# Seven-product scheme extended to the second column half in the last MLP piece, with relu-square moved to ScalarE and the closing norm reordered

A Trainium2 kernel in Tile, reviewed for correctness before it was run.

## The reference

~~~python
import jax, jax.numpy as jnp
from jax import lax
import numpy as np
D_MODEL = 2048
BATCH = 1
SEQ = 256
DEPTH = 1
N_META = 16
POOL_WIDTH = D_MODEL // 2
POOL_WINDOWS = (2, 4, 8, 16)
N_POOL_GROUPS = len(POOL_WINDOWS)
POOL_GROUP_DIM = POOL_WIDTH // N_POOL_GROUPS
CONV_WIDTH = D_MODEL // 2
CONV_KERNEL = 31
D_FF = 4 * D_MODEL
IN_COLS = POOL_WIDTH + 2 * CONV_WIDTH + 2 * D_MODEL
RMS_EPS = 1e-6
LN_EPS = 1e-5
kernel_name = "hybrid_pool_conformer_gated_block"
def rms_norm(x, g):
    xf = x.astype(jnp.float32)
    y = xf * lax.rsqrt(jnp.mean(xf * xf, axis=-1, keepdims=True) + RMS_EPS)
    return (y * g.astype(jnp.float32)).astype(x.dtype)
def layer_norm(x, g, b):
    xf = x.astype(jnp.float32)
    mu = jnp.mean(xf, axis=-1, keepdims=True)
    var = jnp.mean(jnp.square(xf - mu), axis=-1, keepdims=True)
    y = (xf - mu) * lax.rsqrt(var + LN_EPS)
    return (y * g.astype(jnp.float32) + b.astype(jnp.float32)).astype(x.dtype)
def causal_multiscale_pool(z, w_grp, scale):
    B, L, _ = z.shape
    zf = z.astype(jnp.float32).reshape(B, L, N_POOL_GROUPS, POOL_GROUP_DIM)
    cs = jnp.cumsum(zf, axis=1)
    pos = jnp.arange(L)
    means = []
    for g, w in enumerate(POOL_WINDOWS):
        csg = cs[:, :, g]
        lag = jnp.pad(csg[:, : L - w], ((0, 0), (w, 0), (0, 0)))
        cnt = jnp.minimum(pos + 1, w).astype(jnp.float32)[None, :, None]
        means.append((csg - lag) / cnt)
    pooled = jnp.stack(means, axis=2)
    d = (pooled - zf).astype(z.dtype)
    y = jnp.einsum('blgc,gcd->blgd', d, w_grp).reshape(B, L, POOL_WIDTH)
    return y * scale
def conformer_conv(v, gate, w_dw, b_dw, ln_g, ln_b):
    a = v * jax.nn.sigmoid(gate)
    c = lax.conv_general_dilated(
        a, w_dw[:, None, :], window_strides=(1,),
        padding=[(CONV_KERNEL - 1, 0)],
        dimension_numbers=('NWC', 'WIO', 'NWC'),
        feature_group_count=CONV_WIDTH) + b_dw
    return jax.nn.silu(layer_norm(c, ln_g, ln_b))
def setup_inputs(seed: int = 0) -> dict:
    key = jax.random.key(seed)
    ks = jax.random.split(key, 24)
    f32 = jnp.float32
    n = lambda k, shape, s: jax.random.normal(k, shape, f32) * s
    gain = lambda k, shape: 1.0 + 0.05 * jax.random.normal(k, shape, f32)
    return {
        "x": jax.random.normal(ks[0], (BATCH, SEQ, D_MODEL), f32),
        "meta": n(ks[1], (N_META, D_MODEL), 1.0),
        "g_pre_mix": gain(ks[2], (DEPTH, D_MODEL)),
        "w_in": n(ks[3], (DEPTH, D_MODEL, IN_COLS), D_MODEL ** -0.5),
        "w_pool_grp": n(ks[4], (DEPTH, N_POOL_GROUPS, POOL_GROUP_DIM, POOL_GROUP_DIM), POOL_GROUP_DIM ** -0.5),
        "pool_scale": gain(ks[5], (DEPTH, POOL_WIDTH)),
        "w_pool_out": n(ks[6], (DEPTH, POOL_WIDTH, D_MODEL), POOL_WIDTH ** -0.5),
        "w_dw": n(ks[7], (DEPTH, CONV_KERNEL, CONV_WIDTH), CONV_KERNEL ** -0.5),
        "b_dw": n(ks[8], (DEPTH, CONV_WIDTH), 0.02),
        "conv_ln_g": gain(ks[9], (DEPTH, CONV_WIDTH)),
        "conv_ln_b": n(ks[10], (DEPTH, CONV_WIDTH), 0.02),
        "w_conv_out": n(ks[11], (DEPTH, CONV_WIDTH, D_MODEL), CONV_WIDTH ** -0.5),
        "w_o": n(ks[12], (DEPTH, D_MODEL, D_MODEL), D_MODEL ** -0.5),
        "g_post_mix": gain(ks[13], (DEPTH, D_MODEL)),
        "g_pre_mlp": gain(ks[14], (DEPTH, D_MODEL)),
        "w_up": n(ks[15], (DEPTH, D_MODEL, D_FF), D_MODEL ** -0.5),
        "w_down": n(ks[16], (DEPTH, D_FF, D_MODEL), D_FF ** -0.5),
        "g_post_mlp": gain(ks[17], (DEPTH, D_MODEL)),
    }
def reference(x, meta, g_pre_mix, w_in, w_pool_grp, pool_scale, w_pool_out,
              w_dw, b_dw, conv_ln_g, conv_ln_b, w_conv_out, w_o, g_post_mix,
              g_pre_mlp, w_up, w_down, g_post_mlp):
    B = x.shape[0]
    meta_b = jnp.broadcast_to(meta[None].astype(x.dtype), (B, N_META, D_MODEL))
    h = jnp.concatenate([meta_b, x], axis=1)
    splits = np.cumsum([POOL_WIDTH, CONV_WIDTH, CONV_WIDTH, D_MODEL]).tolist()
    for l in range(DEPTH):
        u = rms_norm(h, g_pre_mix[l])
        proj = u @ w_in[l]
        z_pool, v_conv, g_conv, gate_a, gate_b = jnp.split(proj, splits, axis=-1)
        y_a = causal_multiscale_pool(z_pool, w_pool_grp[l], pool_scale[l]) @ w_pool_out[l]
        y_b = conformer_conv(v_conv, g_conv, w_dw[l], b_dw[l],
                             conv_ln_g[l], conv_ln_b[l]) @ w_conv_out[l]
        m = jax.nn.sigmoid(gate_a) * y_a + jax.nn.sigmoid(gate_b) * y_b
        h = h + rms_norm(m @ w_o[l], g_post_mix[l])
        u = rms_norm(h, g_pre_mlp[l])
        f = jnp.square(jax.nn.relu(u @ w_up[l])) @ w_down[l]
        h = h + rms_norm(f, g_post_mlp[l])
    return h[:, N_META:]
_drawn_inputs = setup_inputs
def setup_inputs(seed=0):
    import zlib
    import numpy as np
    out = dict(_drawn_inputs(seed))
    spreads = {}
    factors = {'b_dw': 3.682, 'conv_ln_b': 6.905}
    for name, (base, spread) in spreads.items():
        noise = np.random.default_rng([zlib.crc32(name.encode()), seed]).standard_normal(out[name].shape)
        drawn = base * np.exp(spread * noise) if base else spread * noise
        out[name] = __import__('jax').numpy.asarray(drawn.astype(out[name].dtype))
    for name, factor in factors.items():
        out[name] = (out[name] * factor).astype(out[name].dtype)
    return out
~~~

## The kernel before

This version passed the check below.

Parts that the change does not touch are left out, as marked.

~~~python
import heapq
import itertools
from contextlib import ExitStack
import concourse.bass as bass
import concourse.tile as tile
from concourse import mybir
from concourse.masks import make_identity
from concourse._compat import with_exitstack
F32 = mybir.dt.float32
F32R = mybir.dt.float32r
AF = mybir.ActivationFunctionType
ALU = mybir.AluOpType
PSUM = bass.MemoryType.PSUM
P = 128
CK = 4
CW = 512
RMS_EPS = 1e-6
LN_EPS = 1e-5
ADDS_FOR = {"P5": ("B11", "B12"), "P6": ("B11", "B22"), "P7": ("B12", "B22"), "P4": ("B11", "B21"),
            "Q5": ("C11", "C12"), "Q6": ("C11", "C22"), "Q7": ("C12", "C22"), "Q4": ("C11", "C21")}
PIECE_SUMS = ('P5 P6 Q4 Q5', 'P6 P7 Q5', 'P4 P5 P6', 'P5 P6')
FIRST_PIECE = "U1a0 U1a1 U1b0 U1b1 Q1 U0a0+ P1 U0a1+ P2 U0b0+ Q5 P5 Q7 P6 Q2 P3 P7 U0b1+ Q6 Q3 Q4 P4"
PIECE = "U1a0 Q1 U1a1 U1b0 U1b1 P1 U0a0+ Q5 U0a1+ Q7 P5 Q3 P6 U0b0+ P3 Q6 P7 U0b1+ Q2 P2 P4 Q4"
NEXT_TO_LAST = "U1a0 Q1 U1a1 U1b0 U1b1 P1 U0a0+ Q5 P5 U0a1+ Q7 P6 Q3 Q6 P3 U0b0+ P7 U0b1+ P2 Q4 P4 Q2"
LAST_PIECE = "U1a0 U1a1 U1b0 U1b1 P1 X3 P5 X1 P3 P6 P2 P7 X2 X4 P4"
DUMMIES = (12, 3)
SQUARES_FROM = 5
AFTER_G0 = [("z", 0), ("z", 1), ("v", 1), ("z", 2), ("g", 1), ("v", 2), ("g", 2), ("z", 3),
            ("v", 3), ("g", 3)]
MAIN = (
    "p30 p11 p10 p00 p20 p01 fu a0P1 p31 p21 k1 a0P5 a0P6 a0P3 a0P7 a2P1 a02 a0P2 a0P4 a13 "
# ... lines 32 to 36 left out
SUMMED = {('gate0', 0): '467', ('gate0', 2): '56', ('gate1', 0): '5', ('co', 2): '456', ('o', 0): '456'}
MOVED_TAPS = {}
LOW_BY_DMA = "19 7 p30"
LAY_BEHIND = 2
class Plan:
    HOP = 0.05
    ISSUE = {"SP": (0.4, 1.09), "POOL": (1.28, 2.44)}
    LANDS = 1.13
    SHARE = {"SP": (1.0, 1.0, 1.0), "POOL": (3.55, 3.55, 3.55)}
# ... lines 46 to 59 left out
    def add(self, engine, cost, f, reads=(), writes=(), late=0.0):
        i = len(self.work)
        before = set()
        for b in reads:
# ... lines 64 to 72 left out
        for b in writes:
            self.writer[b] = i
            self.readers[b] = []
        if engine == "PE":
            before = {b for b in before if self.work[b][0] != "PE"}
        before.discard(i)
        self.work.append((engine, cost, f, sorted(before), late))
    def order(self):
# ... lines 81 to 112 left out
        def next_landing(t):
            stamp[0] += 1
            if moving:
                share = shares()
                wait = min(m[0] / share[q] for q, m in moving.items())
                push(t + max(0.0, wait) * sum(share.values()), "lands", stamp[0])
        def release(i):
            e = self.work[i][0]
# ... lines 121 to 180 left out
class LoadedPlan(Plan):
    ISSUE = {"SP": (0.4, 1.36), "POOL": (1.28, 2.05)}
    LANDS = 0.93
    SHARE = {"SP": (1.0, 2.54, 4.08), "POOL": (3.66, 3.66, 3.66)}
@with_exitstack
def hybrid_block(ctx: ExitStack, tc: tile.TileContext, ins: dict, out: bass.AP):
# ... lines 187 to 189 left out
    T, D = x.shape
    M = meta.shape[0]
    L = M + T
    NT = T // P
    KD = D // P
    w_in = ins["w_in"][0]
    w_grp = ins["w_pool_grp"][0]
    NG, GD, _ = w_grp.shape
# ... lines 198 to 203 left out
    TAPS, CC = w_dw.shape
    PW = NG * GD
    KP = PW // P
    KC = CC // P
    FF = w_up.shape[1]
    PAD = TAPS - 1 - M
    assert PAD >= 0 and KP == KC == 8
    const = ctx.enter_context(tc.tile_pool(name="const", bufs=1))
    big = ctx.enter_context(tc.tile_pool(name="big", bufs=1))
    raws = ctx.enter_context(tc.tile_pool(name="raws", bufs=3))
    parts = ctx.enter_context(tc.tile_pool(name="parts", bufs=1))
    tmp = ctx.enter_context(tc.tile_pool(name="tmp", bufs=2))
    psA = ctx.enter_context(tc.tile_pool(name="psA", bufs=6, space=PSUM))
    dram = ctx.enter_context(tc.tile_pool(name="dram", bufs=1, space=bass.MemoryType.DRAM))
    psB = ctx.enter_context(tc.tile_pool(name="psB", bufs=2, space=PSUM))
    def f32(ap):
        return ap.bitcast(F32)
    def acc_tile(name):
        return psA.tile([P, CW], F32, tag="acc", name=name)
    def misc_tile(name):
        return psB.tile([P, CW], F32, tag="misc", name=name)
# ... lines 225 to 227 left out
    LATER = (0, None)
    FETCH = (0, late)
    credit = {"us": 0.0}
    def flush(n=0):
        while len(late) > n:
            late.pop(0)()
    def drain(us=None):
        credit["us"] += us or 0.0
        while pending and (us is None or credit["us"] >= pending[0][0]):
# ... lines 237 to 248 left out
        credit["us"] = min(credit["us"], pending[0][0]) if pending else 0.0
    def columns(w, k0, nk, c0, shape=(CK, CW)):
        ck, cw = shape
        return [(w[(k0 + kc) * P:(k0 + kc + ck) * P, c0:c0 + cw]
                 .rearrange("(k p) c -> p k c", p=P), shape) for kc in range(0, nk, ck)]
    NB = D // CW
    G0 = PW + 2 * CC
    HALF = (2 * CK, CW // 2)
    HALF_CW = CW // 2
    stream = []
    FIRST = KD // HALF[0]
# ... lines 260 to 262 left out
    UP = len(stream)
    spare = {UP + 1: "s0", UP + 2: "s1"}
    PF = 2 * CW
    NP = FF // PF
# ... lines 267 to 270 left out
    LINE = 16
    PLACES = {}
    KEYS = [f"{tag}{b}" for tag in ("lo", "hi") for b in range(3)]
    ready = {}
    def part_room(key, name):
        return parts.tile([P, CK * CW + 3 * LINE], F32R, tag=key, name=name)
# ... lines 277 to 284 left out
    def open_chunk():
# ... lines 286 to 291 left out
        raw = raws.tile([P, CK * CW], F32, tag="raw", name=f"raw_{n}")
        if n in spare:
            both = big.tile([P, 2, CK * CW], F32R, tag=spare[n], name=f"parts_{n}")
# ... lines 295 to 332 left out
    ident = const.tile([P, P], F32, name="ident")
    make_identity(nc, ident)
    ones = const.tile([P, P], F32, name="ones")
    nc.gpsimd.memset(ones, 1.0)
    warm = const.tile([P, 1], F32, name="warm")
    def warm_up(func):
        nc.scalar.activation(warm, ones[:, 0:1], func)
    const.tile([P, 3 * LINE], F32, name="shift")
    x_in = big.tile([P, NT, D], F32, tag="k8", bufs=2, name="x_in")
    m_in = big.tile([M, D], F32, tag="a", name="m_in")
    xv = x.rearrange("(t p) d -> p t d", p=P)
    XB = D // CW
# ... lines 345 to 348 left out
    vecs = const.tile([P, n_cols], F32, name="vecs")
    def load_rows(queue, *names):
        rows = tmp.tile([48, P], F32, tag="g", name=f"rows_{names[0]}")
# ... lines 352 to 363 left out
    X_COLS = CW // 2
    X_BEHIND = {(0, 2): 1, (0, 4): 2, (0, 6): 3, (0, 8): 4, (1, 2): 5, (1, 4): 6, (1, 6): 7}
# ... lines 366 to 368 left out
    KM = P // M
    m_wide = tmp.tile([P, KD // KM, P], F32, tag="v", bufs=5, name="m_wide")
# ... lines 371 to 376 left out
    ssq = const.tile([P, NT + 1, XB], F32, name="ssq")
    taps_in = big.tile([TAPS, CC], F32, tag="c", name="taps_in")
# ... lines 379 to 391 left out
    PITCH = -(-L // (4 * LINE)) * 4 * LINE
    K_FIRST = 13
    class Tokens:
        shape = (P, KD, 2, L)
        def __init__(self, *tags):
            tiles = [big.tile([P, shift + (2 * nk - 1) * PITCH + L], F32R, tag=tag,
# ... lines 398 to 420 left out
    def meta_tiles():
# ... lines 422 to 426 left out
        mt = tmp.tile([P, KD * M], F32, tag="v", bufs=5, name="mt").rearrange(
# ... lines 428 to 436 left out
    def sq_tile(b, t):
# ... lines 438 to 440 left out
        junk = tmp.tile([P, CW], F32, tag="junk", bufs=1, name=f"sqx_{b}_{t}")
# ... lines 442 to 449 left out
    rb = const.tile([P, L], F32, name="rb")
    sc = {}
    def mm3(acc, hi, lo, act, k, cs, first, last):
        off = act.shape[3] - acc.shape[1]
        for n, (w, a) in enumerate(((hi, 0), (hi, 1), (lo, 0))):
            nc.tensor.matmul(acc, w[:, k[0], cs], act[:, k[1], a, off:],
                             start=first and n == 0, stop=last and n == 2)
    def mm2_high(acc, hi, act, k, cs, start, ts=slice(0, T), stop=False):
        off = act.shape[3] - T
        nc.tensor.matmul(acc.rearrange("p (a t) -> p a t", a=2)[:, :, ts], hi[:, k[0], cs],
                         act[:, k[1], :, off + ts.start:off + ts.stop], start=start, stop=stop,
                         skip_group_check=True)
    def mm2_low(acc, lo, act, k, cs, stop=False):
        off = act.shape[3] - T
        nc.tensor.matmul(acc[:, :T], lo[:, k[0], cs], act[:, k[1], 0, off:],
# ... lines 465 to 470 left out
    taps = const.tile([P, KC, TAPS], F32, name="taps")
# ... lines 472 to 483 left out
    LEAD = 3
# ... lines 485 to 518 left out
    class Lazy:
        def __init__(self, tag, shape, name, dtype=F32, **kw):
            self.make = lambda: big.tile(shape, dtype, tag=tag, name=name, **kw)
# ... lines 522 to 578 left out
    GK = GD // P
    QW = 4
# ... lines 581 to 595 left out
    ZONES = {"v": PW, "g": PW + CC, "z": 0}
    def source(raw):
        kind, a_, b_ = raw
        if kind == "grp":
# ... lines 600 to 604 left out
    TEXT = {"1": "11", "5": "11", "6": "11", "4": "11", "3": "22", "7": "12", "2": "21"}
    ADDS = {"5": "12", "6": "22", "7": "22", "4": "21"}
# ... lines 607 to 621 left out
    STAGE = {"p": "po", "a": "gate0", "b": "gate1", "c": "co", "o": "o"}
# ... lines 623 to 666 left out
    for r in range(3):
        rooms[r] = (lambda t: lambda: t)(raws.tile([P, CK * CW], F32, tag="raw", name=f"raw_p{r}"))
# ... lines 669 to 682 left out
    def low_by_dma(m_, q):
        low_at[m_] = q
        raw = raw_of(products[m_])
        src, (rows, _) = source(raw)
        def minus_high(a=room_at[raw]):
            nc.scalar.activation(rooms[q]().bitcast(F32R), rooms[a](), AF.Copy, scale=-1.0)
        def add_raw():
# ... lines 690 to 722 left out
    done_uses = [0]
    def half_names(m_):
        q = (slot0 + m_) % 3
        return [f"hi{q}", f"lo{q}"]
# ... lines 727 to 772 left out
    def squares_left():
# ... lines 774 to 776 left out
        def mean():
            box["tot"] = tot = tmp.tile([P, NT + 1], F32, tag="tot", name="tot0")
            nc.vector.reduce_sum(tot, ssq, axis=mybir.AxisListType.X)
            nc.vector.tensor_scalar(tot, tot, 1.0 / D, RMS_EPS, op0=ALU.mult, op1=ALU.add)
        def root():
            box["q"] = tmp.tile([P, NT + 1], F32, tag="rs", bufs=1, name="rs_q_in")
            nc.scalar.activation(box["q"], box["tot"], AF.Sqrt)
            warm_up(AF.Sigmoid)
        def newton():
            sc["r"] = r = const.tile([P, NT + 1], F32, name="r_in")
# ... lines 787 to 793 left out
    vt = [tmp.tile([P, L], F32, tag="v", bufs=5, name=f"v_{j}") for j in range(5)]
    gt = {}
    def g_tile(j):
        if j not in gt:
            gt[j] = tmp.tile([P, L], F32, tag="g", name=f"g_{j}")
# ... lines 799 to 890 left out
    def pool(g):
# ... lines 892 to 904 left out
        def diff():
            box["dm"] = dm = tmp.tile([P, GK, T], F32, tag="junk", bufs=1, name=f"dm_{g}")
# ... lines 907 to 1032 left out
    FORM = {"7": 0, "5": 1, "6": 2, "3": 3}
# ... lines 1034 to 1197 left out
    DIRECT = {"1": (0, 0), "2": (1, 0), "4": (1, 1)}
    INTO = {"1": (1, 0), "6": (1, 0), "7": (1, 0), "4": (1, 0), "5": (0, 1), "3": (0, 1), "2": (0, 0)}
    F_OF = {("gate0", 0): ("fu", K0_f), ("gate1", 0): ("fu", K0_f), ("co", 0): ("fc", K0_c),
# ... lines 1201 to 1238 left out
    BLOCKS = [f"{t}{n}" for t in (1, 2) for n in (1, 2)]
# ... lines 1240 to 1306 left out
    class Norm:
        def __init__(self, name):
            self.ssq = const.tile([P, NT, NB], F32, name=f"ssq_{name}")
            self.v, self.q, self.r = (const.tile([P, NT, 1], F32, name=f"{n}_{name}")
                                      for n in "vqr")
        def start(self, t):
            nc.vector.reduce_sum(self.v[:, t], self.ssq[:, t, :NB - 1], axis=mybir.AxisListType.X)
            nc.vector.tensor_scalar(self.v[:, t], self.v[:, t], 1.0 / D, RMS_EPS,
                                    op0=ALU.mult, op1=ALU.add)
        def steps(self, t, last=None):
            v, q, r = self.v[:, t], self.q[:, t], self.r[:, t]
            def root():
# ... lines 1319 to 1333 left out
    ssq2 = const.tile([P, NT, NB], F32, name="ssq2")
    kept = dram.tile([P, NT, D], F32, name="kept")
    H_ROOMS = (5, 6)
    def square_of(src, norm, t, n, scale=1.0):
        junk = tmp.tile([P, CW], F32, tag="junk", bufs=1, name=f"sq_{norm}_{n}_{t}")
# ... lines 1339 to 1521 left out
    KH = PF // (2 * P)
    forms = []
    for b in range(2):
        room = big.tile([P, KD * T], F32R, tag=f"s{b}", name=f"forms_{b}")
        forms.append(room.rearrange("p (f k a t) -> p f k a t", f=4, k=KH, a=2))
    F_raw = big.tile([P, 2 * NT * D // 2], F32, tag="k8", bufs=2, name="F_raw")
    F = F_raw[:, :NT * D // 2].rearrange("p (t n c) -> p t n c", t=NT, n=2)
    G = big.tile([P, NT, 2, CW], F32, tag="um8", name="G")
    def total_of(t, n):
        return (F[:, t, n, :], f"F{2 * t + n}") if n < 2 else (G[:, t, n - 2, :], f"G{2 * t + n - 2}")
    Q = F_raw[:, NT * D // 2:].rearrange("p (f k t) -> p f k t", f=4, k=KH)
# ... lines 1533 to 1535 left out
    for b, tag in enumerate("ac"):
        room_of[b] = big.tile([P, CK * CW], F32, tag=tag, name=f"raw_{tag}")
    for b in range(3):
        room_of[2 + b] = raws.tile([P, CK * CW], F32, tag="raw", name=f"raw_m{b}")
# ... lines 1540 to 1553 left out
    RAW_OF = {"1": "11", "5": "11", "6": "11", "4": "11", "3": "22", "7": "12", "2": "21"}
    RAW_OF = {p + k: b + r for p, b in ("PB", "QC") for k, r in RAW_OF.items()}
    AT = {"B11": (0, 0), "B12": (0, 1), "B21": (1, 0), "B22": (1, 1),
# ... lines 1557 to 1594 left out
    def rooms_of_h1():
        room = big.tile([P, len(H_ROOMS), CK * CW], F32, tag="k8", bufs=2, name="raw_h1")
# ... lines 1597 to 1603 left out
    for m_, (hi_, lo_, _) in enumerate(opened):
        split_at[m_] = {"hi": hi_, "lo": lo_}
    def raw_in(room):
        return room_of[room][:, :CK * CW]
    def split_of(m_, n, room, rows):
# ... lines 1609 to 1618 left out
    def weights(m_):
        while uses and uses[0][0] <= m_:
            done = len(last_use_order) - len(uses)
            _, what, raws_ = uses.pop(0)
            rooms = [room_at[r] for r in raws_]
            names = [f"raw{r}" for r in rooms]
            if what == "sum":
                plan.add("DVE", 2.22, lambda r=rooms: nc.vector.tensor_add(
                    raw_in(r[0]), raw_in(r[0]), raw_in(r[1])),
                         reads=names, writes=names[:1], late=0.13)
            elif what[:5] == "bring":
                src, (rows, _) = source(what[6:], raws_[0][1])
                plan.add("POOL", 5.38, lambda r=rooms[0], k=rows, src=src: nc.gpsimd.dma_start(
                    raw_in(r).rearrange("p (k c) -> p k c", k=k), src,
                    accum_op=ALU.add), reads=names, writes=names, late=0.0)
            else:
                n, q = first_n + m_, (first_n + m_) % 3
                if products[m_][0][0] == "U":
                    PLACES[n] = (2, 1)
                high, low = split_of(m_, n, rooms[0], HALF[0] if products[m_][0][0] == "U" else CK)
                plan.add("ACT", 1.82, high, reads=names, writes=(f"hi{q}",), late=0.13)
                plan.add("DVE", 2.22, low, reads=names + [f"hi{q}"], writes=(f"lo{q}",), late=0.13)
            for r in raws_:
                if last_use[r] == done:
# ... lines 1643 to 1645 left out
    rr2 = const.tile([P, NT], F32, name="rr2")
    def squared_norm2():
        nc.vector.reduce_sum(rr2, ssq2, axis=mybir.AxisListType.X)
        nc.vector.tensor_scalar(rr2, rr2, 1.0 / D, RMS_EPS, op0=ALU.mult, op1=ALU.add)
        nc.vector.reciprocal(rr2, rr2)
    def up_pair(h, pr, i, accs, acc_names, s_name, s_tile):
        box = {}
        def half(j):
            def f():
                box[j] = tmp.tile([P, T], F32, tag="v", bufs=5, name=f"half_{h}{pr}{j}_{i}")
                nc.scalar.copy(box[j], accs[j][:, :T])
            return f
        def total(j):
# ... lines 1659 to 1663 left out
        for j in range(2):
            plan.add("ACT", 0.32, half(j), reads=(acc_names[j],), writes=(f"t{j}",), late=0.1)
            plan.add("DVE", 0.35, total(j), reads=(acc_names[j], f"t{j}"), writes=(s_name,),
                     late=0.1)
        relu_squared(h, pr, i, s_name, box)
    def relu_squared(h, pr, i, s_name, box):
        ks = slice(2 * pr, 2 * pr + 2)
        G = forms[h]
        def relu_square():
            nc.vector.scalar_tensor_tensor(box["s"], box["s"], 0.0, box["s"],
                                           op0=ALU.max, op1=ALU.mult)
        def a_(f):
            return box["s"][:, :, f * P:(f + 1) * P]
        def q_(f):
            return Q[:, f, ks, :]
        A = f"A{h}{pr}"
        plan.add("DVE", 0.66, relu_square, reads=(s_name,), writes=(s_name,), late=0.1)
        if with_forms(i) and h == 0:
            plan.add("ACT", 0.32, lambda: nc.scalar.copy(q_(S1Q), a_(A2)),
                     reads=(s_name,), writes=(f"q1{pr}",), late=0.1)
            plan.add("DVE", 0.35, lambda: nc.vector.tensor_sub(q_(S3Q), a_(A1), a_(A2)),
                     reads=(s_name,), writes=(f"q3{pr}",), late=0.1)
        elif with_forms(i):
            plan.add("DVE", 0.35, lambda: nc.vector.tensor_sub(q_(S1Q), q_(S1Q), a_(A2)),
                     reads=(s_name, f"q1{pr}"), writes=(f"q1{pr}",), late=0.1)
            plan.add("DVE", 0.35, lambda: nc.vector.scalar_tensor_tensor(
                q_(S2Q), q_(S3Q), -1.0, a_(A2), op0=ALU.mult, op1=ALU.subtract),
                reads=(s_name, f"q3{pr}"), writes=(f"q3{pr}",), late=0.1)
            plan.add("DVE", 0.35, lambda: nc.vector.tensor_add(q_(S4Q), a_(A1), q_(S2Q)),
                     reads=(s_name, f"q3{pr}"), writes=(f"q4{pr}",), late=0.1)
        def dst(part):
            return G[:, A1:A2 + 1, ks, part, :]
        def src():
            return box["s"].rearrange("p j (f t) -> p f j t", f=2)
        plan.add("ACT", 0.6, lambda: nc.scalar.copy(dst(0), src()), reads=(s_name,), writes=(A,),
                 late=0.1)
        plan.add("DVE", 0.62, lambda: nc.vector.tensor_sub(dst(1), src(), f32(dst(0))),
                 reads=(s_name, A), writes=(A + "l",), late=0.1)
        if not with_forms(i):
            return
        if h == 0 and pr == 1:
# ... lines 1705 to 1709 left out
    def split_form(b, f, name, q, q_name):
        G = forms[b]
        src = [f"{q_name}{pr}" for pr in range(2)]
        plan.add("ACT", 0.6, lambda: nc.scalar.copy(G[:, f, :, 0, :], Q[:, q]),
                 reads=src, writes=(name,), late=0.1)
        plan.add("DVE", 0.62, lambda: nc.vector.tensor_sub(
            G[:, f, :, 1, :], Q[:, q], f32(G[:, f, :, 0, :])),
            reads=src + [name], writes=(name + "l",), late=0.1)
    def up_done(h, pr, i, accs, acc_names):
# ... lines 1719 to 1721 left out
        else:
            up_pair(h, pr, i, accs, acc_names, "s",
                    lambda: Q[:, SQ].rearrange("p k t -> p (k t)"))
    def act_names(h, f):
        if f in (A1, A2):
            return [f"A{h}{pr}{l}" for pr in range(2) for l in ("", "l")]
        name = {(0, S3): "S3", (0, S1): "S1", (1, S2): "S2", (1, S4): "S4"}[h, f]
        return [name, name + "l"]
    def down(acc, box, h, f, start, stop, cs=slice(0, CW)):
        for k in range(KH):
            for n, (a_, w_) in enumerate(((0, "hi"), (0, "lo"), (1, "hi"))):
                nc.tensor.matmul(acc, forms[h][:, f, k, a_, :], box[w_][:, k, cs],
                                 start=start and k == 0 and n == 0,
                                 stop=stop and k == KH - 1 and n == 2, skip_group_check=True)
    FORM = {"1": (0, A1), "2": (1, A1), "3": (1, S4), "4": (1, A2), "5": (0, S1),
            "6": (1, S2), "7": (0, S3)}
    BANK = {"P1": "a", "P6": "a", "P7": "a", "P4": "a", "P5": "b", "P3": "b", "P2": "b",
            "Q1": "x11", "Q5": "x11", "Q6": "x11", "Q7": "x11",
            "Q2": "x00", "Q3": "x10", "Q4": "x01"}
    OPENS = ("P1", "P5", "P2", "Q1", "Q5", "Q6", "Q7")
    DIRECT = ("Q2", "Q3", "Q4")
    GIVES = {"P1": (0, 0, 1, True), "P2": (0, 0, 1, False), "P3": (0, 1, 1, False),
             "P4": (1, 0, 1, True), "P5": (1, 1, 1, True), "P6": (0, 1, -1, True),
             "P7": (1, 1, -1, False),
             "Q1": (0, 2, 1, True), "Q6": (0, 3, 1, True), "Q7": (1, 2, 1, True),
             "Q5": (1, 3, 1, True)}
    def give(s, i):
        t, n, sign, first_ = GIVES[s]
        bank = banks[BANK[s]]
        dst, name = total_of(t, n)
        if i == 0 and first_:
            plan.add("ACT", 0.5, lambda: nc.scalar.activation(dst, bank, AF.Copy, scale=float(sign)),
                     reads=(BANK[s], name), writes=(name,), late=0.1)
        else:
            op = nc.vector.tensor_add if sign > 0 else nc.vector.tensor_sub
            plan.add("DVE", 0.61, lambda: op(dst, dst, bank), reads=(BANK[s], name),
                     writes=(name,), late=0.1)
    def combine():
        g1, g6, g7, g5 = (G[:, t, n, :] for t in range(2) for n in range(2))
        def item(op, dst, a_, b_, writes):
            plan.add("DVE", 0.61, lambda: op(dst, a_, b_), reads=[f"G{k}" for k in range(4)],
                     writes=(writes,), late=0.1)
        item(nc.vector.tensor_add, g6, g6, g1, "G1")
        item(nc.vector.tensor_add, g7, g7, g6, "G2")
        item(nc.vector.tensor_sub, g6, g5, g6, "G1")
        item(nc.vector.tensor_sub, g5, g5, g7, "G3")
        for t in range(NT):
            for n in (2, 3):
                seed(t, n)
    def seed(t, n):
        src, name = total_of(t, n)
        if (t, n) == (1, 3):
            seed_half(0)
        else:
            bank = f"x{n - 2}{t}"
            plan.add("DVE", 0.61, lambda: nc.vector.tensor_add(banks[bank], banks[bank], src),
                     reads=(name, bank), writes=(bank,), late=0.1)
    def seed_half(e):
        bank, cs = LAST_HALVES[e]
        src, name = total_of(1, 3)
        plan.add("ACT", 0.32, lambda: nc.scalar.copy(banks[bank][:, cs], src[:, cs]),
                 reads=(name,), writes=(bank,), late=0.1)
    LAST_HALVES = [(b, slice(e * HALF_CW, (e + 1) * HALF_CW)) for e, b in enumerate(("x11", "u0"))]
    def half_names(m_):
        q = (first_n + m_) % 3
        return [f"hi{q}", f"lo{q}"]
    def product_up(m_, s, i):
        h, pr, c = int(s[1]), "ab".index(s[2]), int(s[3])
        pair = [banks["u0"], banks["u1"]]
        for j in range(2):
            def f(j=j):
                for k in range(HALF[0]):
                    kk = c * HALF[0] + k
                    mm2(pair[j], split_at[m_]["hi"], split_at[m_]["lo"], u2, (k, kk),
                        slice(j * P, (j + 1) * P), kk == 0, kk == KD - 1)
            plan.add("PE", 2.725, f, reads=half_names(m_), writes=(f"u{j}",), late=0.2)
        if c == 1:
            up_done(h, pr, i, pair, ("u0", "u1"))
    def product_plain(m_, s, i):
        h, n = AT[s]
        for t, f in ((0, A1), (1, A2)):
            for name, cs in LAST_HALVES if (t, n) == (1, 3) else ((f"x{n - 2}{t}", slice(0, CW)),):
                plan.add("PE", 2.72 * (cs.stop - cs.start) / CW, lambda f=f, name=name, cs=cs: down(
                    banks[name][:, cs], split_at[m_], h, f, False, h == 1, cs),
                    reads=half_names(m_) + act_names(h, f), writes=(name,))
    def add_bank(t, n, name):
        dst, blk = total_of(t, n)
        plan.add("DVE", 0.61, lambda: nc.vector.tensor_add(dst, dst, banks[name]),
                 reads=(name, blk), writes=(blk,), late=0.1)
    LAST_BANK = {(0, 0): "a", (0, 1): "b", (1, 0): "u0", (1, 1): "u1"}
    def product_last(m_, s, i):
        h, n = AT[s]
        for t, f in ((0, A1), (1, A2)):
            name = LAST_BANK[n, t]
            plan.add("PE", 2.72, lambda t=t, f=f, name=name: down(
                banks[name], split_at[m_], h, f, h == 0, h == 1),
                reads=half_names(m_) + act_names(h, f), writes=(name,))
        for t in range(NT if h == 1 else 0):
            add_bank(t, n, LAST_BANK[n, t])
    def product_block(m_, s, i):
        h, f = FORM[s[1]]
        start, stop = s in OPENS or s in DIRECT and i == 0, s not in DIRECT
        plan.add("PE", 2.725, lambda: down(banks[BANK[s]], split_at[m_], h, f, start, stop),
                 reads=half_names(m_) + act_names(h, f), writes=(BANK[s],), late=0.2)
        if s not in DIRECT:
            give(s, i)
    def last_of_first(j):
        def f():
            for k in range(CK):
                kk = 3 * CK + k
                cs = slice(j * P, (j + 1) * P)
                if kk < KD - 1:
                    mm2(accs[j], hi, lo, u2, (k, kk), cs, False, False)
                else:
                    mm2_low(accs[j], lo, u2, (k, kk), cs)
                    mm2_high(accs[j], hi, u2, (k, kk), cs, False, stop=True)
        return f
    q0 = (first_n - 1) % 3
    for j in range(4):
        plan.add("PE", 1.36, last_of_first(j), reads=(f"hi{q0}", f"lo{q0}"),
                 writes=(f"x{j // 2}{j % 2}",))
    loads()
    for t in range(NT):
        plan.add("ACT", 0.92, lambda t=t: square_h1(t, NB - 1),
                 reads=[f"raw{r}" for r in H_ROOMS], writes=("junk", "ssq2"))
    free_rooms += H_ROOMS
    loads()
    plan.add("DVE", 0.5, squared_norm2, reads=("ssq2",), writes=("rr2",))
    for pr in range(2):
        up_done(0, pr, 0, accs[2 * pr:2 * pr + 2], [f"x{pr}{j}" for j in range(2)])
    m_ = 0
    tail = len(products) - 3
    for s, i in steps:
        for w in range(m_, min(m_ + 3, len(products))):
            weights(w)
        if m_ >= tail:
            break
        {"U": product_up, "X": product_plain, "P": product_block, "Q": product_block,
         "Y": product_last}[s[0]](m_, s, i)
        m_ += 1
        if (s, i) == (steps[len(steps) - 1 - [t[0][0] for t in reversed(steps)].index("Q")]):
            combine()
        if m_ == len(products) - len(LAST_PIECE.split()) + 1 + max(
                n for n, w in enumerate(LAST_PIECE.split()) if w[0] == "U"):
            seed_half(1)
    def bring_row(room, src):
        plan.add("SP", 2.95, lambda: nc.sync.dma_start(raw_in(room), src),
                 writes=(f"raw{room}",))
    room_s = next(r for r in free_rooms if r not in H_ROOMS)
    free_rooms.remove(room_s)
    room_g, *rooms_h = (free_rooms.pop(0) for _ in range(NT + 1))
    bring_row(room_g, ins["g_post_mlp"].broadcast_to([P, D]))
    for t, room in enumerate(rooms_h):
        bring_row(room, kept[:, t, :])
    def dst_of(t, c0, c1):
        half_, room = c0 // (D // 2), (F, G)
        c0, c1 = c0 - half_ * D // 2, c1 - half_ * D // 2
        return room[half_][:, t].rearrange("p n c -> p (n c)")[:, c0:c1]
    LAST_IN = {(1, 0): "a", (0, 2): "x00", (1, 2): "x01", (0, 3): "x10"}
    def sum_of_squares(t, n):
        src, name = total_of(t, n)
        if (t, n) in LAST_IN:
            name = LAST_IN[t, n]
            src = banks[name]
        plan.add("ACT", 0.92, lambda: square_of(src, norm3.ssq, t, n, rr2[:, t:t + 1]),
                 reads=(name, "rr2"),
                 writes=("junk", f"ssq{t}{n}"))
    def times_g(t, n):
        dst, name = total_of(t, n)
        bank = LAST_IN.get((t, n), name)
        src = banks.get(bank, dst)
        plan.add("DVE", 0.69, lambda: nc.vector.tensor_mul(dst, src, raw_in(room_g)[:, block(n)]),
                 reads=(name, bank, f"raw{room_g}"), writes=(f"out{t}{n}", name))
    def columns_done(t, *ns):
        for n in ns:
            sum_of_squares(t, n)
            times_g(t, n)
    def begin_norm(t):
        def f():
            v = norm3.v[:, t]
            if t == 0:
                nc.scalar.activation(norm3.r[:, 1], ones[:, 0:1], AF.Abs_reciprocal_sqrt)
            nc.vector.reduce_sum(v, norm3.ssq[:, t, :NB - 1], axis=mybir.AxisListType.X)
            nc.vector.tensor_scalar(v, v, -4.0 / D, -4.0 * RMS_EPS, op0=ALU.mult, op1=ALU.add)
        plan.add("DVE", 0.4, f, reads=[f"ssq{t}{n}" for n in range(NB - 1)], writes=(f"v{t}",))
    def minus4_mean(dst, t, ssq):
        nc.vector.scalar_tensor_tensor(dst, ssq, -4.0 / D, norm3.v[:, t],
                                       op0=ALU.mult, op1=ALU.add)
    def end_norm(t, ssq, between=lambda: None):
        v, q, r = norm3.v[:, t], norm3.q[:, t], norm3.r[:, t]
        nc.scalar.activation(r, ssq, AF.Abs_reciprocal_sqrt, bias=v, scale=-4.0 / D)
        nc.scalar.activation(ssq2[:, t, 0:1], r, AF.Copy, scale=rr2[:, t:t + 1])
        minus4_mean(q, t, ssq)
        between()
        nc.vector.scalar_tensor_tensor(v, r, q, r, op0=ALU.mult, op1=ALU.mult)
        nc.vector.scalar_tensor_tensor(r, v, 3.0, ssq2[:, t, 0:1],
                                       op0=ALU.add, op1=ALU.mult)
    def finish_down(t, cuts, ahead=()):
        for n, (c0, c1) in enumerate(zip(cuts, cuts[1:])):
            dst = dst_of(t, c0, c1)
            def f(dst=dst, c0=c0, c1=c1, queue=(nc.sync, nc.scalar)[t * n % 2]):
                nc.vector.scalar_tensor_tensor(dst, dst, norm3.r[:, t],
                                               raw_in(rooms_h[t])[:, c0:c1],
                                               op0=ALU.mult, op1=ALU.add)
                queue.dma_start(ov[:, t, c0:c1], dst)
            plan.add("DVE", (c1 - c0 + 151) / 960 - 0.02, f,
                     reads=[f"out{t}{b}" for b in range(c0 // CW, (c1 - 1) // CW + 1)]
                     + [f"r{t}", f"raw{rooms_h[t]}"], writes=ahead)
    at_end = {s: m_ + n for n, (s, _) in enumerate(products[tail:])}
    def end_half(s, t, bank, cs=slice(0, CW), name=None):
        w, f = at_end[s], (A1, A2)[t]
        plan.add("PE", 2.72 * (cs.stop - cs.start) / CW, lambda: down(
            banks[bank][:, cs], split_at[w], 1, f, False, True, cs),
            reads=half_names(w) + act_names(1, f), writes=(name or bank,), late=0.2)
    end_half("X2", 0, "x00")
    end_half("X4", 0, "x10")
    columns_done(0, 0, 1, 2)
    begin_norm(0)
    columns_done(0, 3)
    plan.add("DVE", 1.0, lambda: end_norm(0, norm3.ssq[:, 0, NB - 1:]),
             reads=("v0", f"ssq0{NB - 1}"), writes=("r0",))
    rest = raw_in(room_s)[:, CW:2 * CW]
    rest_cols = slice((NB - 1) * CW, D)
    def scale_and_add(n):
        def f():
            part = rest[:, block(n - NB + 1)]
            nc.scalar.activation(part, total_of(0, n)[0], AF.Copy, scale=norm3.r[:, 0])
            nc.gpsimd.dma_start(part, kept[:, 0, block(n)], accum_op=ALU.add)
        plan.add("ACT", 0.58, f, reads=("r0", f"out0{n}"), writes=(f"rest{n}",))
    scale_and_add(NB - 1)
    finish_down(0, (0, CW), ("first out",))
    end_half("X2", 1, "x01")
    first_10, name_10 = total_of(1, 0)
    plan.add("DVE", 0.61, lambda: nc.vector.tensor_add(banks["a"], banks["a"], first_10),
             reads=(name_10, "a"), writes=("a",), late=0.1)
    plan.add("PE", 2.725, lambda: down(banks["a"], split_at[at_end["P4"]], *FORM["4"], False, True),
             reads=half_names(at_end["P4"]) + act_names(*FORM["4"]), writes=("a",), late=0.2)
    columns_done(1, 1, 2, 0)
    begin_norm(1)
    last_ssq = const.tile([P, 2], F32, name="last_ssq")
    for e, (bank, cs) in enumerate(LAST_HALVES):
        end_half("X4", 1, bank, cs)
        def square_half(e=e, bank=bank, cs=cs):
            junk = tmp.tile([P, CW], F32, tag="junk", bufs=1, name=f"sq_last_{e}")
            nc.scalar.activation(junk[:, cs], banks[bank][:, cs], AF.Square, scale=rr2[:, 1:2],
                                 accum_out=last_ssq[:, e:e + 1])
        def times_half(bank=bank, cs=cs):
            c0 = (NB - 1) * CW
            nc.vector.tensor_mul(G[:, 1, 1, cs], banks[bank][:, cs],
                                 raw_in(room_g)[:, c0 + cs.start:c0 + cs.stop])
        def norm_half(e=e, times_half=times_half):
            if e == 0:
                times_half()
                minus4_mean(norm3.v[:, 1], 1, last_ssq[:, 0:1])
            else:
                end_norm(1, last_ssq[:, 1:2], times_half)
        plan.add("ACT", 0.6, square_half, reads=(bank,), writes=("junk", f"ssq13{e}"), late=0.1)
        plan.add("DVE", (0.5, 1.1)[e], norm_half,
                 reads=(f"ssq13{e}", "v1", bank, "G3", f"raw{room_g}") + (() if e == 0 else
                                                                        ("next out",)),
                 writes=("v1", "G3", f"out13{e}") + (("r1", "out13") if e else ()))
        if e == 0:
            finish_down(0, (CW, 2 * CW, 3 * CW), ("next out",))
    plan.add("DVE", 0.01, lambda: nc.sync.dma_start(ov[:, 0, rest_cols], rest),
             reads=("r1", "rest3"), writes=("rest out",))
    finish_down(1, (0, 384, D // 2, D // 2 + CW, D - HALF_CW, D))
    plan.emit()
_INS = ["x", "meta", "g_pre_mix", "w_in", "w_pool_grp", "pool_scale", "w_pool_out", "w_dw",
        "b_dw", "conv_ln_g", "conv_ln_b", "w_conv_out", "w_o", "g_post_mix", "g_pre_mlp",
        "w_up", "w_down", "g_post_mlp"]
def kernel(**inputs):
    import numpy as _np
    import concourse.bacc as _bacc
    from concourse.bass_utils import run_bass_kernel_spmd as _run
    nc = _bacc.Bacc("TRN2", target_bir_lowering=False, num_devices=1)
    arrays, args = {}, {}
    for name in _INS:
        a = _np.ascontiguousarray(inputs[name])
        arrays[f"in_{name}_dram"] = a
        args[name] = nc.dram_tensor(f"in_{name}_dram", a.shape, mybir.dt.from_np(a.dtype),
                                    kind="ExternalInput").ap()
    out = nc.dram_tensor("out_0_dram", inputs["x"].shape, F32, kind="ExternalOutput").ap()
# ... lines 2004 to 2008 left out
~~~

## The change

The last piece of the down projection used plain products (X1 to X4) for output columns 1024 to 2047. It now uses the same seven Q products as the other pieces, so one block product fewer runs on TensorE. Block (1,3) is complete once the held sums are combined, and only three banks are seeded. Q4 and P4 come last, with P4 split into two half-bank accumulations so that the final norm can start early. Relu and square go to ScalarE to relieve VectorE.

~~~diff
--- before.py
+++ after.py
@@ -17,13 +17,13 @@
 RMS_EPS = 1e-6
 LN_EPS = 1e-5
 ADDS_FOR = {"P5": ("B11", "B12"), "P6": ("B11", "B22"), "P7": ("B12", "B22"), "P4": ("B11", "B21"),
             "Q5": ("C11", "C12"), "Q6": ("C11", "C22"), "Q7": ("C12", "C22"), "Q4": ("C11", "C21")}
-PIECE_SUMS = ('P5 P6 Q4 Q5', 'P6 P7 Q5', 'P4 P5 P6', 'P5 P6')
+PIECE_SUMS = ('P5 P6 Q4 Q5', 'P6 P7 Q5', 'P4 P5 P6', 'P5 P6 Q5 Q6')
 FIRST_PIECE = "U1a0 U1a1 U1b0 U1b1 Q1 U0a0+ P1 U0a1+ P2 U0b0+ Q5 P5 Q7 P6 Q2 P3 P7 U0b1+ Q6 Q3 Q4 P4"
 PIECE = "U1a0 Q1 U1a1 U1b0 U1b1 P1 U0a0+ Q5 U0a1+ Q7 P5 Q3 P6 U0b0+ P3 Q6 P7 U0b1+ Q2 P2 P4 Q4"
 NEXT_TO_LAST = "U1a0 Q1 U1a1 U1b0 U1b1 P1 U0a0+ Q5 P5 U0a1+ Q7 P6 Q3 Q6 P3 U0b0+ P7 U0b1+ P2 Q4 P4 Q2"
-LAST_PIECE = "U1a0 U1a1 U1b0 U1b1 P1 X3 P5 X1 P3 P6 P2 P7 X2 X4 P4"
+LAST_PIECE = "U1a0 U1a1 U1b0 U1b1 P1 Q1 P5 Q5 P3 Q6 P6 Q7 P2 Q2 Q3 P7 Q4 P4"
 DUMMIES = (12, 3)
 SQUARES_FROM = 5
 AFTER_G0 = [("z", 0), ("z", 1), ("v", 1), ("z", 2), ("g", 1), ("v", 2), ("g", 2), ("z", 3),
             ("v", 3), ("g", 3)]
@@ -1668,17 +1668,19 @@
         relu_squared(h, pr, i, s_name, box)
     def relu_squared(h, pr, i, s_name, box):
         ks = slice(2 * pr, 2 * pr + 2)
         G = forms[h]
-        def relu_square():
-            nc.vector.scalar_tensor_tensor(box["s"], box["s"], 0.0, box["s"],
-                                           op0=ALU.max, op1=ALU.mult)
+        def relu():
+            nc.scalar.activation(box["s"], box["s"], AF.Relu)
+        plan.add("ACT", 0.53, relu, reads=(s_name,), writes=(s_name,), late=0.1)
+        def square():
+            nc.scalar.activation(box["s"], box["s"], AF.Square)
         def a_(f):
             return box["s"][:, :, f * P:(f + 1) * P]
         def q_(f):
             return Q[:, f, ks, :]
         A = f"A{h}{pr}"
-        plan.add("DVE", 0.66, relu_square, reads=(s_name,), writes=(s_name,), late=0.1)
+        plan.add("ACT", 0.53, square, reads=(s_name,), writes=(s_name,), late=0.1)
         if with_forms(i) and h == 0:
             plan.add("ACT", 0.32, lambda: nc.scalar.copy(q_(S1Q), a_(A2)),
                      reads=(s_name,), writes=(f"q1{pr}",), late=0.1)
             plan.add("DVE", 0.35, lambda: nc.vector.tensor_sub(q_(S3Q), a_(A1), a_(A2)),
@@ -1765,24 +1767,16 @@
         item(nc.vector.tensor_add, g7, g7, g6, "G2")
         item(nc.vector.tensor_sub, g6, g5, g6, "G1")
         item(nc.vector.tensor_sub, g5, g5, g7, "G3")
         for t in range(NT):
-            for n in (2, 3):
+            for n in (2, 3)[:NT - t]:
                 seed(t, n)
     def seed(t, n):
         src, name = total_of(t, n)
-        if (t, n) == (1, 3):
-            seed_half(0)
-        else:
-            bank = f"x{n - 2}{t}"
-            plan.add("DVE", 0.61, lambda: nc.vector.tensor_add(banks[bank], banks[bank], src),
-                     reads=(name, bank), writes=(bank,), late=0.1)
-    def seed_half(e):
-        bank, cs = LAST_HALVES[e]
-        src, name = total_of(1, 3)
-        plan.add("ACT", 0.32, lambda: nc.scalar.copy(banks[bank][:, cs], src[:, cs]),
-                 reads=(name,), writes=(bank,), late=0.1)
-    LAST_HALVES = [(b, slice(e * HALF_CW, (e + 1) * HALF_CW)) for e, b in enumerate(("x11", "u0"))]
+        bank = f"x{n - 2}{t}"
+        plan.add("DVE", 0.61, lambda: nc.vector.tensor_add(banks[bank], banks[bank], src),
+                 reads=(name, bank), writes=(bank,), late=0.1)
+    LAST_HALVES = [(b, slice(e * HALF_CW, (e + 1) * HALF_CW)) for e, b in enumerate(("a", "u0"))]
     def half_names(m_):
         q = (first_n + m_) % 3
         return [f"hi{q}", f"lo{q}"]
     def product_up(m_, s, i):
@@ -1819,9 +1813,9 @@
         for t in range(NT if h == 1 else 0):
             add_bank(t, n, LAST_BANK[n, t])
     def product_block(m_, s, i):
         h, f = FORM[s[1]]
-        start, stop = s in OPENS or s in DIRECT and i == 0, s not in DIRECT
+        start, stop = s in OPENS or s in DIRECT and i == 0, s not in DIRECT or i == NP - 1
         plan.add("PE", 2.725, lambda: down(banks[BANK[s]], split_at[m_], h, f, start, stop),
                  reads=half_names(m_) + act_names(h, f), writes=(BANK[s],), late=0.2)
         if s not in DIRECT:
             give(s, i)
@@ -1849,22 +1843,25 @@
     plan.add("DVE", 0.5, squared_norm2, reads=("ssq2",), writes=("rr2",))
     for pr in range(2):
         up_done(0, pr, 0, accs[2 * pr:2 * pr + 2], [f"x{pr}{j}" for j in range(2)])
     m_ = 0
-    tail = len(products) - 3
+    tail = len(products) - 2
+    last_held = max(n for n, (s, _) in enumerate(products) if s in ("Q1", "Q5", "Q6", "Q7"))
     for s, i in steps:
         for w in range(m_, min(m_ + 3, len(products))):
             weights(w)
         if m_ >= tail:
             break
         {"U": product_up, "X": product_plain, "P": product_block, "Q": product_block,
          "Y": product_last}[s[0]](m_, s, i)
         m_ += 1
-        if (s, i) == (steps[len(steps) - 1 - [t[0][0] for t in reversed(steps)].index("Q")]):
+        if m_ == last_held + 1:
             combine()
-        if m_ == len(products) - len(LAST_PIECE.split()) + 1 + max(
-                n for n, w in enumerate(LAST_PIECE.split()) if w[0] == "U"):
-            seed_half(1)
+    first_10, name_10 = total_of(1, 0)
+    for bank, cs in LAST_HALVES:
+        plan.add("DVE", 0.35, lambda bank=bank, cs=cs: nc.vector.tensor_add(
+            banks[bank][:, cs], banks["a"][:, cs], first_10[:, cs]),
+            reads=(name_10, "a"), writes=(bank,), late=0.1)
     def bring_row(room, src):
         plan.add("SP", 2.95, lambda: nc.sync.dma_start(raw_in(room), src),
                  writes=(f"raw{room}",))
     room_s = next(r for r in free_rooms if r not in H_ROOMS)
@@ -1876,15 +1873,15 @@
     def dst_of(t, c0, c1):
         half_, room = c0 // (D // 2), (F, G)
         c0, c1 = c0 - half_ * D // 2, c1 - half_ * D // 2
         return room[half_][:, t].rearrange("p n c -> p (n c)")[:, c0:c1]
-    LAST_IN = {(1, 0): "a", (0, 2): "x00", (1, 2): "x01", (0, 3): "x10"}
+    LAST_IN = {(0, 2): "x00", (1, 2): "x01", (0, 3): "x10"}
     def sum_of_squares(t, n):
         src, name = total_of(t, n)
         if (t, n) in LAST_IN:
             name = LAST_IN[t, n]
             src = banks[name]
-        plan.add("ACT", 0.92, lambda: square_of(src, norm3.ssq, t, n, rr2[:, t:t + 1]),
+        plan.add("ACT", 0.92, lambda: square_of(src, norm3.ssq, t, n - t, rr2[:, t:t + 1]),
                  reads=(name, "rr2"),
                  writes=("junk", f"ssq{t}{n}"))
     def times_g(t, n):
         dst, name = total_of(t, n)
@@ -1902,9 +1899,9 @@
             if t == 0:
                 nc.scalar.activation(norm3.r[:, 1], ones[:, 0:1], AF.Abs_reciprocal_sqrt)
             nc.vector.reduce_sum(v, norm3.ssq[:, t, :NB - 1], axis=mybir.AxisListType.X)
             nc.vector.tensor_scalar(v, v, -4.0 / D, -4.0 * RMS_EPS, op0=ALU.mult, op1=ALU.add)
-        plan.add("DVE", 0.4, f, reads=[f"ssq{t}{n}" for n in range(NB - 1)], writes=(f"v{t}",))
+        plan.add("DVE", 0.4, f, reads=[f"ssq{t}{n}" for n in range(t, NB - 1 + t)], writes=(f"v{t}",))
     def minus4_mean(dst, t, ssq):
         nc.vector.scalar_tensor_tensor(dst, ssq, -4.0 / D, norm3.v[:, t],
                                        op0=ALU.mult, op1=ALU.add)
     def end_norm(t, ssq, between=lambda: None):
@@ -1927,15 +1924,8 @@
             plan.add("DVE", (c1 - c0 + 151) / 960 - 0.02, f,
                      reads=[f"out{t}{b}" for b in range(c0 // CW, (c1 - 1) // CW + 1)]
                      + [f"r{t}", f"raw{rooms_h[t]}"], writes=ahead)
     at_end = {s: m_ + n for n, (s, _) in enumerate(products[tail:])}
-    def end_half(s, t, bank, cs=slice(0, CW), name=None):
-        w, f = at_end[s], (A1, A2)[t]
-        plan.add("PE", 2.72 * (cs.stop - cs.start) / CW, lambda: down(
-            banks[bank][:, cs], split_at[w], 1, f, False, True, cs),
-            reads=half_names(w) + act_names(1, f), writes=(name or bank,), late=0.2)
-    end_half("X2", 0, "x00")
-    end_half("X4", 0, "x10")
     columns_done(0, 0, 1, 2)
     begin_norm(0)
     columns_done(0, 3)
     plan.add("DVE", 1.0, lambda: end_norm(0, norm3.ssq[:, 0, NB - 1:]),
@@ -1949,38 +1939,36 @@
             nc.gpsimd.dma_start(part, kept[:, 0, block(n)], accum_op=ALU.add)
         plan.add("ACT", 0.58, f, reads=("r0", f"out0{n}"), writes=(f"rest{n}",))
     scale_and_add(NB - 1)
     finish_down(0, (0, CW), ("first out",))
-    end_half("X2", 1, "x01")
-    first_10, name_10 = total_of(1, 0)
-    plan.add("DVE", 0.61, lambda: nc.vector.tensor_add(banks["a"], banks["a"], first_10),
-             reads=(name_10, "a"), writes=("a",), late=0.1)
-    plan.add("PE", 2.725, lambda: down(banks["a"], split_at[at_end["P4"]], *FORM["4"], False, True),
-             reads=half_names(at_end["P4"]) + act_names(*FORM["4"]), writes=("a",), late=0.2)
-    columns_done(1, 1, 2, 0)
+    w = at_end["Q4"]
+    plan.add("PE", 2.725, lambda: down(banks["x01"], split_at[w], *FORM["4"], False, True),
+             reads=half_names(w) + act_names(*FORM["4"]), writes=("x01",), late=0.2)
+    columns_done(1, 1, 3, 2)
     begin_norm(1)
     last_ssq = const.tile([P, 2], F32, name="last_ssq")
     for e, (bank, cs) in enumerate(LAST_HALVES):
-        end_half("X4", 1, bank, cs)
+        w = at_end["P4"]
+        plan.add("PE", 1.36, lambda w=w, bank=bank, cs=cs: down(
+            banks[bank][:, cs], split_at[w], *FORM["4"], False, True, cs),
+            reads=half_names(w) + act_names(*FORM["4"]), writes=(bank,), late=0.2)
         def square_half(e=e, bank=bank, cs=cs):
             junk = tmp.tile([P, CW], F32, tag="junk", bufs=1, name=f"sq_last_{e}")
             nc.scalar.activation(junk[:, cs], banks[bank][:, cs], AF.Square, scale=rr2[:, 1:2],
                                  accum_out=last_ssq[:, e:e + 1])
         def times_half(bank=bank, cs=cs):
-            c0 = (NB - 1) * CW
-            nc.vector.tensor_mul(G[:, 1, 1, cs], banks[bank][:, cs],
-                                 raw_in(room_g)[:, c0 + cs.start:c0 + cs.stop])
+            nc.vector.tensor_mul(first_10[:, cs], banks[bank][:, cs], raw_in(room_g)[:, cs])
         def norm_half(e=e, times_half=times_half):
             if e == 0:
                 times_half()
                 minus4_mean(norm3.v[:, 1], 1, last_ssq[:, 0:1])
             else:
                 end_norm(1, last_ssq[:, 1:2], times_half)
-        plan.add("ACT", 0.6, square_half, reads=(bank,), writes=("junk", f"ssq13{e}"), late=0.1)
+        plan.add("ACT", 0.6, square_half, reads=(bank,), writes=("junk", f"ssq10{e}"), late=0.1)
         plan.add("DVE", (0.5, 1.1)[e], norm_half,
-                 reads=(f"ssq13{e}", "v1", bank, "G3", f"raw{room_g}") + (() if e == 0 else
+                 reads=(f"ssq10{e}", "v1", bank, name_10, f"raw{room_g}") + (() if e == 0 else
                                                                         ("next out",)),
-                 writes=("v1", "G3", f"out13{e}") + (("r1", "out13") if e else ()))
+                 writes=("v1", name_10, f"out10{e}") + (("r1", "out10") if e else ()))
         if e == 0:
             finish_down(0, (CW, 2 * CW, 3 * CW), ("next out",))
     plan.add("DVE", 0.01, lambda: nc.sync.dma_start(ov[:, 0, rest_cols], rest),
              reads=("r1", "rest3"), writes=("rest out",))
~~~

## The check

The check is the build for the chip, then a run in the instruction-level simulator with its race detector on. The run must end, and the outputs must be finite and agree with the reference within bounds. The ways it can end:

A. it passes
B. a data race: two accesses to the same memory (SBUF, PSUM or DRAM) that nothing orders, a PSUM bank conflict among them
C. a semaphore race: a wait that different increments can meet, or an increment or clear that is not ordered with a wait and can change what the wait sees
D. deadlock or hang: instructions wait on each other for ever, whether the build finds the cycle, the simulator stops, or the run times out
E. NaN or inf turns up in an output or on the way
F. wrong values: finite, but they differ from the reference by more than the check allows
G. a read of memory that was never written or still holds another tile's data, or an access out of bounds
H. the build refuses the kernel: no space, an operand or instruction that the hardware rules do not allow, or a check of the builder such as low-precision accumulation
I. the chip stops the program with an error

## The review, before the run

**Product order.** The raw of B11 must serve P1, P5, P6, P4 in that order, and B12 must be used by P5 before P7. The new `LAST_PIECE` keeps this for P and for Q. Bank `a` receives P1, P6, P7, P4; bank `b` receives P5, P3, P2. Both are right for `OPENS` and `GIVES`.

**Combine and seeds.** `last_held` is the index of the last Q7, so `combine()` is planned after its give and before Q2. `(2, 3)[:NT - t]` seeds (0,2), (0,3) and (1,2). Block (1,3) is Q5 − U3 and needs no direct product, so leaving it in G3 is right.

**PSUM bits.** The half adds write `a[:, 0:256]` and `u0[:, 256:512]` from VectorE, and P4 then accumulates with `start=False`. The Trainium skill's PSUM page says engine writes leave the written-bits alone. Columns 256–511 of `u0` had theirs set by `mm2_high`, and the version before relied on the same. Each half add has one PSUM input and one SBUF input, which is allowed. `stop` is now also true for direct Q products at `i == NP - 1`.

**Norm indices.** For t = 1, `n - t` maps columns 1, 3, 2 to slots 0, 2, 1. `begin_norm` reads slots 0–2 under the names ssq11 to ssq13. Column 0 goes through `last_ssq`. `out10` is written before `finish_down(1, …)`. Safe.

**Relu and square.** Two in-place ScalarE activations are chained by `s_name`. Square(Relu(s)) equals max(s,0)·s. Safe.

**Tail.** `tail = len(products) - 2`, so `at_end` holds Q4 = tail and P4 = tail + 1. All weights are planned before the break, so the rooms for `room_g`, `rooms_h` and `room_s` are released. Safe as far as the shown code goes.

**Least trust: the planned Q4 product.** `Plan.add` does not run its function. It stores it with `self.work.append((engine, cost, f, sorted(before), late))`, and everything runs at `plan.emit()` on the last line. The new code reads:

`w = at_end["Q4"]`
`plan.add("PE", 2.725, lambda: down(banks["x01"], split_at[w], *FORM["4"], False, True), …)`

This lambda does not bind `w`. The loop over `LAST_HALVES` further down, in the same function scope, does `w = at_end["P4"]`. Its own lambda binds with `lambda w=w, bank=bank, cs=cs`, but the Q4 lambda sees the final value. At emit time it evaluates `split_at[at_end["P4"]]`. The old `end_half` was immune, because there `w` was local to each call.

`reads=half_names(w)` is evaluated at once and still names Q4's parts. The plan therefore believes the order is right. Tile synchronises the tiles actually read, so no race shows.

The effect is that bank x01, block (1,2), receives A22·(B11+B12+B22+B21) where it needs A22·(C11+C12+C22+C21). The shapes are equal, so nothing refuses it.

Size: the inner dimension of this product is 512 of FF = 8192. The difference of two four-term sums has eight times the variance of one weight. The relative variance of the error in that block is about 512·8/8192 = 0.5, so the error is about 0.7 of the block's own spread. It covers tokens 128–255, columns 1024–1535. Through `sum_of_squares(1, 2)` it also shifts the norm of those whole rows by several percent. All of it is finite.

**Could it fail earlier?** P4's split reuses Q3's parts room and takes about 2.2 µs on ScalarE before its low part starts on VectorE. P7 keeps TensorE busy for 2.7 µs after Q3, so P4's parts are probably emitted before Q4's matmuls. The margin is about half a microsecond. If VectorE is busy, the lambda could find a missing key, giving a build error.

Chances: A 4%, B 2%, C 1%, D 3%, E 2%, F 69%, G 9%, H 9%, I 1%.
Forecast: F.

## The result

The version gave wrong values.

~~~text
output 0 (1, 256, 2048): relative error 1.408e-01 (under 2e-2 is asked for); farthest at (0, 223, 1378): 3.0797877311706543 for -0.283170223236084
~~~

## The repair

A later version passed the same check. Against the failing version:

~~~diff
--- before.py
+++ after.py
@@ -1935,19 +1935,19 @@
     def scale_and_add(n):
         def f():
             part = rest[:, block(n - NB + 1)]
             nc.scalar.activation(part, total_of(0, n)[0], AF.Copy, scale=norm3.r[:, 0])
             nc.gpsimd.dma_start(part, kept[:, 0, block(n)], accum_op=ALU.add)
         plan.add("ACT", 0.58, f, reads=("r0", f"out0{n}"), writes=(f"rest{n}",))
     scale_and_add(NB - 1)
     finish_down(0, (0, CW), ("first out",))
     w = at_end["Q4"]
-    plan.add("PE", 2.725, lambda: down(banks["x01"], split_at[w], *FORM["4"], False, True),
+    plan.add("PE", 2.725, lambda w=w: down(banks["x01"], split_at[w], *FORM["4"], False, True),
              reads=half_names(w) + act_names(*FORM["4"]), writes=("x01",), late=0.2)
     columns_done(1, 1, 3, 2)
     begin_norm(1)
     last_ssq = const.tile([P, 2], F32, name="last_ssq")
     for e, (bank, cs) in enumerate(LAST_HALVES):
         w = at_end["P4"]
         plan.add("PE", 1.36, lambda w=w, bank=bank, cs=cs: down(
             banks[bank][:, cs], split_at[w], *FORM["4"], False, True, cs),
             reads=half_names(w) + act_names(*FORM["4"]), writes=(bank,), late=0.2)
~~~

## Why

The fault is one closure that reads its index too late:

`w = at_end["Q4"]`
`plan.add("PE", 2.725, lambda: down(banks["x01"], split_at[w], *FORM["4"], False, True),`

`Plan.add` does not call the function. It stores it with `self.work.append((engine, cost, f, sorted(before), late))`, and the stored work is carried out at `plan.emit()`, the last line of `hybrid_block`. Between the two, the loop over `LAST_HALVES` executes `w = at_end["P4"]` in the same function scope. When the Q4 lambda runs, `w` therefore means P4, and `down` reads `split_at[at_end["P4"]]`. Q4's own split parts are made, but no matmul reads them.

The neighbouring argument `reads=half_names(w) + act_names(*FORM["4"])` is evaluated at the call, so it names Q4's parts. The plan orders the item as intended while its body takes other tiles. Those tiles have the same shape, and Tile orders accesses by the tiles actually used, so neither objects to the substitution. The build completed and the run reached the comparison, so P4's parts must have been registered in `split_at` when the item ran.

Bank `x01` is block (1,2) of the output: t = 1 is tokens 128 to 255, and n = 2 is columns 1024 to 1535. It received A22 times the summed B blocks instead of A22 times the summed C blocks. The farthest element, (0, 223, 1378), lies in that block.

The size fits too. By `ADDS_FOR`, whose sums build up in place in the raws of B11 and C11, each of the two weight sums has four terms. Their difference has eight times the variance of one weight, over an inner dimension of 512 out of 8192. That is 512·8/8192 = 0.5 of the block's own variance in f.

The block is one eighth of the output. The output has a variance of about 3: x, the mixer's normalised term and the MLP's normalised term, each about 1. If the relative error is a ratio of norms, sqrt(0.5 / 8 / 3) is about 0.144, and the tool reports 1.408e-01. The row norm, fed by `sum_of_squares(1, 2)`, also shifts the other columns of tokens 128 to 255 by a few percent. That adds little.

The repair changes one line, to `lambda w=w: down(banks["x01"], split_at[w], ...)`. The default argument is evaluated when the lambda is made, so the item keeps Q4's index. This cures the fault: the matmuls now read the parts that `reads` already named. It does not merely quiet a checker. The repaired version passed the same check with nothing else altered. So the new product order, the three seeds, the half-bank adds, the slot mapping `n - t` and the relu and square on ScalarE played no part in the failure.

Not settled: the arithmetic is an estimate, since no per-block error is printed. The position of the emitted Q4 item relative to P4's splits is not shown either, beyond the fact that the run got through.

## On a chip

By the code, the wrong weights are fixed in the instructions when they are emitted, so a chip would be expected to compute the same kind of finite, wrong block (1,2), and nothing in this fault would itself raise an error. This is not run on a chip; it rests on the code and on the values in the simulator's output.

## The review in hindsight

The review was right about both the case and the cause. The deciding step was to ask when the lambda runs: "`Plan.add` does not run its function", then "This lambda does not bind `w`", then to find the later `w = at_end["P4"]` in the same scope. It also saw why no ordering check would object: `reads=half_names(w)` is evaluated at once, so the plan looks right, and Tile synchronises the tiles actually read.

Its prediction of place, tokens 128 to 255 and columns 1024 to 1535, holds the reported farthest element. Its factor of 0.5 for the block leads to nearly the reported error.

It left 18% on G and H together, which covers the case that P4's parts were not yet made when the lambda ran. That doubt was stated with its margin, and the run closed it. One figure in it is loose: the plan lists 1.82 for the high part on ACT and 2.22 for the low part on DVE, so "about 2.2 µs on ScalarE" is not the listed cost. This does not touch the forecast.

## What to carry to other kernels

When a kernel queues closures and emits them later, list every free variable of each closure and look for a later assignment to it in the same scope. Look hardest where a change has replaced a helper function's local variable by one in the outer scope. Dependency names passed beside the closure are evaluated at once, so they can be right while the body reads something else. If the substituted tile has the same shape, no ordering or shape check need object; here only the comparison with the reference caught it.
